# A change to a kernel

A Trainium2 kernel in raw Bass. Each change is traced through the code before it is run; then its result is given, and at the end why.

## The inputs

From the reference program:

~~~python
D_MODEL = 1024
BATCH = 1
SEQ = 256
DEPTH = 2
N_A_LAYERS = DEPTH // 2
N_B_LAYERS = DEPTH - N_A_LAYERS
LRU_WIDTH = D_MODEL
LRU_HEADS = 8
LRU_BLOCK = LRU_WIDTH // LRU_HEADS
CONV_WIDTH = 4
LRU_C = 8.0
ATTN_HEADS = 16
ATTN_HEAD_DIM = 64
ATTN_WIDTH = ATTN_HEADS * ATTN_HEAD_DIM
Q_BLOCK = 128
PEER_HEADS = 8
PEER_NKEYS = 128
PEER_EXPERTS = PEER_NKEYS * PEER_NKEYS
PEER_TOPK = 16
PEER_QDIM = 256
PEER_HALF = PEER_QDIM // 2
PEER_CHUNK = 128
PLE_DIM = 256
EPS = 1e-6
DEPTH_2 = 1
D_ATTN = D_MODEL // 2
HEAD_DIM_A = 64
N_HEADS_A = D_ATTN // HEAD_DIM_A
DILATED_PAIRS = ((128, 1), (512, 4), (2048, 16))
D_REC = D_MODEL - D_ATTN
HGRN_EXPAND = 128
N_HEADS_R = D_REC // HGRN_EXPAND
HEAD_DIM_R = D_REC // N_HEADS_R
HGRN_CHUNK = 32
D_FORGET = N_HEADS_R * HGRN_EXPAND
D_IN = 3 * D_ATTN + 2 * D_FORGET + 2 * D_REC
N_EXPERTS = 32
TOP_K = 4
D_FF = D_MODEL
SWIGLU_LIMIT = 7.0
SWIGLU_ALPHA = 1.702
MOE_BLOCK = 128
_drawn_inputs = setup_inputs
def setup_inputs(seed=0):
    out = dict(first_inputs(seed))
    for name, value in second_inputs(seed + 1).items():
        if name != "x":
            out[name + "_2"] = value
    return out
def setup_inputs(seed=0):
    import zlib
    import numpy as np
    out = dict(_drawn_inputs(seed))
    spreads = {}
    factors = {'a_b_r': 5.425,
     'a_b_i': 5.209,
     'norm_ffn': 2.799,
     'norm_ple': 4.641,
     'hgrn_lb_2': 3.028,
     'hgrn_norm_w_2': 2.674,
     'g_post_ffn_2': 3.97,
     'b_router_2': 2.669,
     'b_gu_2': 8.0,
     'b_down_2': 8.0}
    for name, (base, spread) in spreads.items():
        noise = np.random.default_rng([zlib.crc32(name.encode()), seed]).standard_normal(out[name].shape)
        drawn = base * np.exp(spread * noise) if base else spread * noise
        out[name] = __import__('jax').numpy.asarray(drawn.astype(out[name].dtype))
    for name, factor in factors.items():
        out[name] = (out[name] * factor).astype(out[name].dtype)
    return out
~~~

## The kernel

This version passes the check below. Parts that the changes do not touch are left out, as marked.

~~~python
from contextlib import ExitStack
import numpy as np
import concourse.bass as bass
from concourse import mybir
F32 = mybir.dt.float32
F32R = mybir.dt.float32r
U32 = mybir.dt.uint32
I32 = mybir.dt.int32
ALU = mybir.AluOpType
ACT = mybir.ActivationFunctionType
AX = mybir.AxisListType
P = 128
T = 256
TT = T // P
D = 1024
KC = D // P
EPS = 1e-6
HEADS = 16
PH = 8
NK = 128
TOPK = 16
E2 = 32
DIL_HEADS = 8
REC_HEADS = 4
CHUNK = 32
RING = 2
SLOT = 4096
ROWS = 12
ROW = 2 * D
PAIRS = PH * TT
PICKS = PAIRS * TOPK
BATCH = 4
DIAGS = 8
NEG = -3.0e38
SC = 0.125
STREAM = (
    ("a_in", 4, "AA"), ("a_gates", 1, "A" * 8), ("a_out", 2, "DD"),
    ("peer_q0", 4, "AA"), ("peer_keys0", 1, "A" * 8),
    ("ple_gate0", 2, "AA"), ("ple_proj0", 1, "DDDD"),
    ("kv", 4, "AA"), ("bq", 2, "AA"), ("bo", 2, "DD"),
    ("peer_q1", 4, "AA"), ("peer_keys1", 1, "A" * 8),
    ("ple_gate1", 2, "AA"), ("ple_proj1", 1, "DDDD"),
    ("ada", 12, "D"), ("mix_in", 7, ("AA", "AA", "AA", "DD", "AA", "AA", "DD")), ("mix_out", 2, "DD"),
)
CAP = 64
BLOCKS = E2 + T * 4 // CAP
HALVES = 12
def stream_plan():
    first, ends, engine, nth = {}, [], [], []
    count = {"A": 0, "D": 0}
    for stage, slots, who in STREAM:
        first[stage] = len(ends)
        for s in range(slots):
            for e in (who[s] if isinstance(who, tuple) else who):
                count[e] += 1
                engine.append(e)
                nth.append(count[e])
            ends.append(len(engine))
    return first, ends, engine, nth
VECS = ("norm_mix0", "norm_mix1", "kv_norm", "norm_ffn0", "norm_ffn1", "norm_ple0", "norm_ple1", "final_norm",
        "conv0", "conv1", "conv2", "conv3", "conv_b", "b_r", "b_i", "lam",
        "g_pre_mix", "g_post_mix", "g_pre_ffn", "g_post_ffn", "mix_norm", "c", "lb",
        "ada0", "ada1", "ada2", "ada3", "ada4", "ada5")
V = {n: i for i, n in enumerate(VECS)}
C_MASK, C_TRI, C_ONES, C_NEG, C_CNT, C_REC, C_RESET = 0, 384, 512, 640, 1024, 1408, 1536
C_IOTA32, C_ECOL, C_END = 1792, 1824, 1832
def constant_tables():
# ... lines 68 to 73 left out
    def count(q0, k0):
        d = (q0 + k) - (k0 + q)
        n = ((d >= 0) & (d <= 128)).astype(np.float32)
        n += ((d >= 0) & (d % 4 == 0) & (d <= 512))
        n += ((d >= 0) & (d % 16 == 0) & (d <= 2048))
        return n.astype(np.float32)
    cnt = np.concatenate([count(0, 0), count(128, 0), count(128, 128)], 1)
    neg = np.where(cnt > 0, 0.0, -1e30).astype(np.float32)
    rec = ((k // CHUNK == q // CHUNK) & (k <= q)).astype(np.float32)
    reset = np.tile((np.arange(T) % CHUNK != 0).astype(np.float32), (P, 1))
    iota = np.tile(np.arange(32, dtype=np.float32), (P, 1))
    small = np.concatenate([np.eye(P, dtype=np.float32), np.tile(np.arange(P, dtype=np.float32), (P, 1))], 1)
    ecol = np.tile(np.arange(P, dtype=np.float32)[:, None], (1, 8))
    late = np.concatenate([mask, tri, one, neg, cnt, rec, reset, iota, ecol], 1)
    assert late.shape[1] == C_END
    return small, late
def build(nc, d):
    FIRST, ENDS, TILE_ENGINE, TILE_NTH = stream_plan()
    def tile0(stage):
        s = FIRST[stage]
        return ENDS[s - 1] if s else 0
    with ExitStack() as ctx:
        def sb(name, shape, dt=F32):
            return ctx.enter_context(nc.sbuf_tensor(name, shape, dt))
        def sem(name):
            return ctx.enter_context(nc.semaphore(name))
        ring = sb("ring", [P, RING, SLOT])
        big = sb("big", [P, 32768])
        def region(at, *shape):
            n = int(np.prod(shape))
            v = big[:, at:at + n]
            if len(shape) == 2:
                return v.rearrange("p (a b) -> p a b", a=shape[0])
            if len(shape) == 3:
                return v.rearrange("p (a b c) -> p a b c", a=shape[0], b=shape[1])
            return v
# ... lines 110 to 112 left out
        ident = small[:, 0:P]
        iota = small[:, P:2 * P]
        vecs = sb("vecs", [P, len(VECS), 8])
# ... lines 116 to 126 left out
        picked = sb("picked", [P, 2, TOPK])
        sv = sb("sv", [P, 2, TOPK])
        si = sb("si", [P, 2, TOPK], U32)
        sif = sb("sif", [P, 2, TOPK])
        work = scratch[:, T:2 * T].rearrange("p (a b) -> p a b", a=TOPK)
        cand = scratch[:, 2 * T:3 * T].rearrange("p (a b) -> p a b", a=TOPK)
        cv = sb("cv", [P, TOPK])
        ci = sb("ci", [P, TOPK], U32)
        cab = sb("cab", [P, 2, TOPK], U32)
        cabf = sb("cabf", [P, 2, TOPK])
        tiny = sb("tiny", [P, 16, 8])
        psum = ctx.enter_context(nc.psum_tensor("psum", [P, 8, 512], F32))
        def V8(name):
            return vecs[:, V[name], :]
        hs = region(0, TT, D)
        uv = [region(ROW * r, ROW) for r in range(ROWS)]
# ... lines 143 to 150 left out
        ple_t = region(4096, TT, D)
        pT = region(6144, 2, T)
        xT2 = region(2048, KC, T)
        kT = region(4096, KC, T)
        qbT = region(6144, KC, T)
        v_sb = region(8192, TT, D)
        oT = region(10240, KC, T)
        late = region(12288, C_END)
        w_sb = region(14336, HEADS, 384)
        lm = region(20480, HEADS, 384)
        za = region(26624, 3, 2, 384)
        zl = region(28928, 2, 384)
        row = region(2048, D)
        diag = region(3072, KC, P)
        modv = sb("modv", [P, 48])
        mod_row = region(4096, 6 * D)
        qaT = region(4096, 4, T)
        kaT = region(5120, 4, T)
        va = region(6144, TT, 512)
        qrT = region(7168, 4, T)
        frT = region(8192, 4, T)
        vr = region(9216, TT, 512)
        gr = region(10240, TT, 512)
        ylow = region(16384, TT, D)
        sm = region(18432, 2, 384)
        em = region(19200, 2, 384)
        pmT = region(19968, 2, 384)
        dnum = region(20736, 8, 4)
        sq = region(20768, TT, D)
        hst = region(22816, 24)
        f_ = region(24576, 4, T)
# ... lines 182 to 199 left out
        G = region(11680, TT, E2)
# ... lines 201 to 211 left out
        S = region(14144, TT, CAP)
        E = region(14272, CAP)
        bgu = region(14336, 2 * D)
        row2 = region(16384, D)
        Y = region(16384, 512)
        SGT = region(16896, T)
        SG = region(17152, TT, 2, CAP)
# ... lines 219 to 226 left out
        GB = region(20992, TT, BLOCKS)
# ... lines 228 to 233 left out
        tile_done = sem("tile_done")
        act_took = sem("act_took")
        dve_took = sem("dve_took")
# ... lines 237 to 247 left out
        cond_sig, cond_ready, diag_ready, row_done, row_taken = (
            sem("cond_sig"), sem("cond_ready"), sem("diag_ready"), sem("row_done"), sem("row_taken"))
        mod_turned = sem("mod_turned")
# ... lines 251 to 273 left out
        def _(sp):
            sp.dma_start(h[:], d["x"][0].rearrange("(a p) d -> p a d", p=P)).then_inc(x_loaded, 16)
            def half(n, f, src, words=SLOT):
                at = f * words // 2
                sp.dma_start(ring[:, n % RING, at:at + words // 2], src[:, at:at + words // 2]).then_inc(
                    loaded[2 * (n % RING) + f], 16)
            def load(n, src, words=SLOT):
                b = n - RING
                for f in range(2):
                    if b >= 0 and f == 0:
                        sp.wait_ge(tile_done, ENDS[b])
                    half(n, f, src, words)
            def plain(stage, w):
                for s in range(w.shape[0]):
                    load(FIRST[stage] + s, w[s])
            def peer(l):
                plain(f"peer_q{l}", d["peer_wq"][l])
                load(FIRST[f"peer_keys{l}"], d["keys"][l], words=16 * NK)
                plain(f"ple_gate{l}", d["ple_gate"][l])
                load(FIRST[f"ple_proj{l}"], d["ple_proj"][l], words=2 * D)
            plain("a_in", d["a_in"])
            load(FIRST["a_gates"], d["a_gates"], words=16 * P)
            plain("a_out", d["a_out"])
            peer(0)
            plain("kv", d["kv"])
            plain("bq", d["bq"])
            plain("bo", d["bo"])
            peer(1)
            plain("ada", d["ada"])
            plain("mix_in", d["mix_in"])
            plain("mix_out", d["mix_out"])
            w = d["moe"]
            sp.wait_ge(tile_done, ENDS[FIRST["mix_out"]])
            for r in range(2):
                sp.dma_start(wring[r], w[0, r]).then_inc(w_loaded[r], 16)
            sp.wait_ge(tile_done, ENDS[FIRST["mix_out"] + 1])
            for r in range(2, HALVES):
                sp.dma_start(wring[r], w[0, r]).then_inc(w_loaded[r], 16)
            sp.wait_ge(cell_ready, 1)
            n = sp.value_load(blocks[0:1, 0:1], min_val=E2, max_val=BLOCKS - 1)
            with sp.Fori(0, n - 1) as i:
                sp.wait_ge(cell_ready, i + 1)
                sp.sem_inc(cell_seen, 1)
                e = sp.value_load(cell[0:1, 0:1], min_val=0, max_val=E2 - 1)
# ... lines 318 to 326 left out
        def _(pe):
            def slot_in(n, extra=0, halves=(0, 1)):
                for f in halves:
                    pe.wait_ge(loaded[2 * (n % RING) + f], extra + 16 * (n // RING + 1))
                return ring[:, n % RING, :]
            def bank_free(m):
                if m >= 3:
                    pe.wait_ge(act_took if TILE_ENGINE[m - 3] == "A" else dve_took, TILE_NTH[m - 3])
            def features(stage, s, rhs, free=bank_free, extra=0, n=None):
                n = FIRST[stage] + s if n is None else n
                w = slot_in(n, extra).rearrange("p (k f) -> p k f", k=KC)
                m = ENDS[n] - 2
                for t in range(2):
                    free(m + t)
                    for f in range(2):
                        c = (2 * t + f) * P
                        for k in range(KC):
                            mm = pe.matmul(psum[:, (m + t) % 3, f * T:(f + 1) * T], w[:, k, c:c + P], rhs[:, k, :],
                                           start=(k == 0), stop=(k == KC - 1))
                    mm.then_inc(tile_done, 1)
            def tokens(stage, s, lhs, free=bank_free, extra=0, n=None):
                n = FIRST[stage] + s if n is None else n
                w = slot_in(n, extra).rearrange("p (k f) -> p k f", k=KC)
                m = ENDS[n] - 2
                for t in range(TT):
                    free(m + t)
                    for k in range(KC):
                        mm = pe.matmul(psum[:, (m + t) % 3, :], lhs[:, k, t * P:(t + 1) * P], w[:, k, :],
                                       start=(k == 0), stop=(k == KC - 1))
                    mm.then_inc(tile_done, 1)
            def turn(i, src=hs):
                pe.wait_ge(hs_ready, 2 * (i + 1))
                for b in range(4):
                    for k in range(2):
                        for t in range(TT):
                            c = (2 * b + k) * P
                            mm = pe.transpose(psum[:, 4 + b, k * T + t * P:k * T + (t + 1) * P],
                                              src[:, t, c:c + P], ident)
                    mm.then_inc(turned, 1)
# ... lines 366 to 372 left out
            for g in range(8):
                pe.wait_ge(conv_ready, min(2 * (g % 4) + 2, 8))
                bank_free(m + g)
                for f in range(2):
                    j = 2 * g + f
                    mm = pe.matmul(psum[:, (m + g) % 3, f * T:(f + 1) * T], w[:, j * P:(j + 1) * P],
                                   xc[:, j % 8, :], start=True, stop=True)
                mm.then_inc(tile_done, 1)
            pe.wait_ge(gated_ready, 1)
            for s in range(2):
                tokens("a_out", s, lru[5])
            def peer(l, i):
                turn(i)
                pe.wait_ge(xT_ready, 4 * (i + 1) + 4 * l)
                for s in range(4):
                    features(f"peer_q{l}", s, xT)
                w = slot_in(FIRST[f"peer_keys{l}"])
                m = tile0(f"peer_keys{l}")
                pe.wait_ge(act_took, TILE_NTH[m - 1])
                for g in range(8):
                    bank_free(m + g)
                    for f in range(4):
                        j = 4 * (g % 4) + f
                        mm = pe.matmul(psum[:, (m + g) % 3, f * P:(f + 1) * P], qT[:, j, (g // 4) * P:(g // 4 + 1) * P],
                                       w[:, j * NK:(j + 1) * NK], start=True, stop=True)
                    mm.then_inc(tile_done, 1)
                for t in range(TT):
                    for k in range(KC):
                        mm = pe.transpose(psum[:, 4 + 2 * t + k // 4, (k % 4) * P:(k % 4 + 1) * P],
                                          xT[:, k, t * P:(t + 1) * P], ident)
                mm.then_inc(x_back, 1)
                pe.wait_ge(act_took, TILE_NTH[m + 7])
                for n in range(PICKS):
                    r, t, at = (PICKS * l + n) % ROWS, n // (PICKS // TT), n % (PICKS // TT)
                    pe.wait_ge(gdiag_ready, PICKS * l + n + 1)
                    for c in range(2):
                        mm = pe.matmul(psum[:, 2 * t + c, :], gdiag[:, n % DIAGS, :],
                                       uv[r][:, D + c * 512:D + (c + 1) * 512],
                                       start=(at == 0), stop=(at == PICKS // TT - 1), skip_group_check=True)
                    mm.then_inc(v_done, 1)
            def ple(l, i):
                turn(i)
                pe.wait_ge(xT_ready, 4 * (i + 1) + 4 * l)
                for s in range(2):
                    tokens(f"ple_gate{l}", s, xT)
                pe.wait_ge(p_loaded, 16 * (l + 1))
                w = slot_in(FIRST[f"ple_proj{l}"])[:, 0:2 * D].rearrange("p (k f) -> p k f", k=2)
                m = tile0(f"ple_proj{l}")
                for g in range(4):
                    bank_free(m + g)
                    for k in range(2):
                        mm = pe.matmul(psum[:, (m + g) % 3, :], pT[:, k, (g // 2) * P:(g // 2 + 1) * P],
                                       w[:, k, (g % 2) * 512:(g % 2 + 1) * 512], start=(k == 0), stop=(k == 1))
                    mm.then_inc(tile_done, 1)
            peer(0, 1)
            ple(0, 2)
            turn(3)
            pe.wait_ge(xT_ready, 20)
            for s in range(2):
                features("kv", s, xT)
            for s in range(2, 4):
                tokens("kv", s, xT)
            for s in range(2):
                features("bq", s, xT2)
            pe.wait_ge(act_took, TILE_NTH[tile0("bo") - 1])
            pe.wait_ge(late_loaded, 16)
            for a in range(HEADS):
                if a >= 4:
                    pe.wait_ge(lm_ready, a - 3)
                r = slice(64 * (a % 2), 64 * (a % 2) + 64)
                z = psum[:, 4 + a % 4, 0:384]
                pe.matmul(z[:, 0:256], kT[r, a // 2, 0:128], qbT[r, a // 2, :], start=True, stop=True)
                pe.matmul(z[:, 256:384], kT[r, a // 2, 128:256], qbT[r, a // 2, 128:256], start=True, stop=True,
                          ).then_inc(z_done, 1)
            tri, ones = late[:, C_TRI:C_TRI + P], late[:, C_ONES:C_ONES + P]
            for a in range(HEADS):
                pe.wait_ge(lm_ready, min(a + 13, HEADS))
                if a >= 4:
                    pe.wait_ge(aexp_in, a - 3)
                z = psum[:, 4 + a % 4, 0:384]
                pe.matmul(z[:, 128:256], ones, lm[:, a, 256:384], start=True, stop=False, skip_group_check=True)
                pe.matmul(z, tri, lm[:, a, :], start=False, stop=True, skip_group_check=True).then_inc(suffix_done, 1)
            for c in range(HEADS // 2):
                pe.wait_ge(a_ready, 2 * c + 2)
                if c >= 4:
                    pe.wait_ge(o_taken, c - 3)
                else:
                    pe.wait_ge(aexp_in, HEADS)
                for s in range(2):
                    a = 2 * c + s
                    o = psum[64 * s:64 * s + 64, 4 + c % 4, 0:256]
                    pe.matmul(o[:, 128:256], v_sb[:, 1, a * 64:a * 64 + 64], w_sb[:, a, 256:384],
                              start=True, stop=False, skip_group_check=True)
                    mm = pe.matmul(o, v_sb[:, 0, a * 64:a * 64 + 64], w_sb[:, a, 0:256],
                                   start=False, stop=True, skip_group_check=True)
                mm.then_inc(o_done, 1)
            pe.wait_ge(o_taken, HEADS // 2)
            for s in range(2):
                tokens("bo", s, oT)
            peer(1, 4)
            ple(1, 5)
            def spread(i):
                pe.wait_ge(diag_ready, i + 1)
                for k in range(KC):
                    mm = pe.matmul(psum[:, 4 + k // 4, (k % 4) * P:(k % 4 + 1) * P], late[:, C_ONES:C_ONES + P],
                                   diag[:, k, :], start=True, stop=True)
                mm.then_inc(row_done, 1)
            pe.wait_ge(late_loaded, 32)
            spread(0)
            pe.wait_ge(cond_ready, 1)
            def turn_mod(s):
                pe.wait_ge(dve_took, TILE_NTH[tile0("ada") + s])
                for j in range(4 * s, 4 * s + 4):
                    mm = pe.matmul(psum[:, 3, j:j + 1], mod_row[0:1, j * P:(j + 1) * P], ident[0:1, 0:1],
                                   start=True, stop=True)
                return mm
            for s in range(12):
                n = FIRST["ada"] + s
                m = ENDS[n] - 1
                bank_free(m)
                for k in range(KC):
                    if k % 4 == 0:
                        w = slot_in(n, halves=(k // 4,)).rearrange("p (k f) -> p k f", k=KC)
                    mm = pe.matmul(psum[0:1, m % 3, :], tiny[:, 0, k:k + 1], w[:, k, :], start=(k == 0), stop=(k == KC - 1))
                mm.then_inc(tile_done, 1)
                if s:
                    turn_mod(s - 1)
            turn_mod(11).then_inc(mod_turned, 1)
            turn(6)
            pe.wait_ge(xT_ready, 32)
            for s in range(7):
                (features if s in (0, 1, 3, 4) else tokens)("mix_in", s, xT)
            pe.wait_ge(act_took, TILE_NTH[tile0("mix_in") + 5])
            def dil_scores(a):
                if a >= 2:
                    pe.wait_ge(da_in, a - 1)
                r = slice(64 * (a % 2), 64 * (a % 2) + 64)
                z = psum[:, 4 + a % 2, 0:384]
                pe.matmul(z[:, 0:128], qaT[r, a // 2, 0:128], kaT[r, a // 2, 0:128], start=True, stop=True)
                pe.matmul(z[:, 128:384], qaT[r, a // 2, 128:256], kaT[r, a // 2, :], start=True, stop=True,
                          ).then_inc(da_done, 1)
            dil_scores(0)
            for a in range(DIL_HEADS):
# ... lines 516 to 518 left out
                for j in range(3):
                    mm = pe.transpose(psum[:, 6, j * P:(j + 1) * P], em[:, a % 2, j * P:(j + 1) * P], ident)
                mm.then_inc(da_turned, 1)
                pe.wait_ge(da_copied, a + 1)
                if a:
                    pe.wait_ge(da_taken, a)
                c = slice(a * 64, a * 64 + 64)
                pe.matmul(psum[:, 7, 0:64], pmT[:, a % 2, 0:128], va[:, 0, c], start=True, stop=True)
                pe.matmul(psum[:, 7, 64:128], pmT[:, a % 2, 128:256], va[:, 0, c], start=True, stop=False)
# ... lines 528 to 530 left out
            for a in range(REC_HEADS):
# ... lines 532 to 534 left out
                for t in range(TT):
                    mm = pe.transpose(psum[:, 4, t * P:(t + 1) * P], kd[:, a, t * P:(t + 1) * P], ident)
                mm.then_inc(kdt_done, 1)
                if a:
# ... lines 539 to 609 left out
            def gather():
                for k in range(KC):
                    for t in range(TT):
                        mm = pe.matmul(psum[:, 2, k * CAP:(k + 1) * CAP], hs[:, t, k * P:(k + 1) * P],
                                       S[:, t, :], start=(t == 0), stop=(t == TT - 1))
                mm.then_inc(gather_done, 1)
            def scatter(stop):
                for t in range(TT):
                    for c in range(2):
                        r = slice(CAP * c, CAP * (c + 1))
                        mm = pe.matmul(psum[:, 4 + 2 * t + c, :], SGT[r, t * P:(t + 1) * P], Y[r, :],
                                       start=False, stop=stop, skip_group_check=True)
                return mm
# ... lines 623 to 675 left out
        def _(act):
            act.dma_start(small[:], d["small"]).then_inc(small_loaded, 16)
            act.dma_start(vecs[:], d["vecs"]).then_inc(small_loaded, 16)
            def tile_in(m, plus=0):
                act.wait_ge(tile_done, plus + (m + 1))
                return psum[:, m % 3, :]
            def root(i):
                act.wait_ge(var_ready, i + 1)
                act.activation(std[:], ms[:], ACT.Sqrt).then_inc(std_ready, 1)
            def two(x):
                return x.rearrange("p (a b) -> p a b", a=2)
            act.wait_ge(spl_ready, 1)
            act.activation(tiny[:, 1, :], tiny[:, 0, :], ACT.Exp, scale=-1.0).then_inc(expl_ready, 1)
            root(0)
            m = tile0("a_in")
            for g in range(4):
                act.activation(gy[:, 2 * g:2 * g + 2, :], two(tile_in(m + g)), ACT.Gelu_apprx_tanh).then_inc(act_took, 1)
            act.wait_ge(pads_ready, 1)
            for g in range(4, 8):
                act.activation(xb[:, 2 * g - 8:2 * g - 6, 3:3 + T], two(tile_in(m + g)), ACT.Copy).then_inc(act_took, 1)
            m = tile0("a_gates")
            for g in range(8):
# ... lines 698 to 710 left out
            def peer(l, i):
                root(i)
                m = tile0(f"peer_q{l}")
                for g in range(8):
                    act.activation(qT[:, 2 * g:2 * g + 2, :], two(tile_in(m + g)), ACT.Copy).then_inc(act_took, 1)
                m = tile0(f"peer_keys{l}")
                for g in range(8):
                    act.activation(scores[:, g // 4, 4 * (g % 4):4 * (g % 4) + 4, :],
                                   tile_in(m + g).rearrange("p (a b) -> p a b", a=4), ACT.Copy).then_inc(act_took, 1)
                def exponents(p):
                    act.wait_ge(gexp_in, PAIRS * l + p + 1)
                    x = gexp[:, p * TOPK:(p + 1) * TOPK]
                    act.activation(x, x, ACT.Exp).then_inc(gexp_out, 1)
                exponents(0)
                exponents(1)
                for p in range(PAIRS):
                    for b in range(TOPK // BATCH):
                        at, nth_batch = p * TOPK + b * BATCH, (PICKS * l + p * TOPK) // BATCH + b
                        cols = slice(at, at + BATCH)
                        act.wait_ge(dots_ready, nth_batch + 1)
                        act.activation(gelu[:, cols], dots[:, cols], ACT.Gelu_apprx_tanh).then_inc(gelu_ready, 1)
                        act.wait_ge(gated_act, nth_batch + 1)
                        for n in range(at, at + BATCH):
                            if n >= DIAGS:
                                act.wait_ge(v_done, PICKS * l + n - DIAGS + 1)
                            act.activation(gdiag[:, n % DIAGS, :], ident, ACT.Copy,
                                           scale=gated[:, n:n + 1]).then_inc(gdiag_ready, 1)
                    if p + 2 < PAIRS:
                        exponents(p + 2)
            def ple(l, i):
                act.wait_ge(v_done, PICKS * (l + 1))
                act.dma_start(pT, d["pT"][l]).then_inc(p_loaded, 16)
                act.dma_start(late, d["late"]).then_inc(late_loaded, 16)
                root(i)
                m = tile0(f"ple_gate{l}")
                for g in range(4):
                    act.activation(gate_sb[:, g % 2, (g // 2) * 512:(g // 2 + 1) * 512], tile_in(m + g),
                                   ACT.Sigmoid).then_inc(act_took, 1)
            peer(0, 1)
            ple(0, 2)
            root(3)
            m = tile0("kv")
            for g in range(4):
                act.activation(kT[:, 2 * g:2 * g + 2, :], two(tile_in(m + g)), ACT.Copy).then_inc(act_took, 1)
            for g in range(4, 8):
                act.activation(v_sb[:, g % 2, (g - 4) // 2 * 512:(g - 4) // 2 * 512 + 512], tile_in(m + g),
                               ACT.Copy).then_inc(act_took, 1)
            m = tile0("bq")
            for g in range(4):
                act.activation(qbT[:, 2 * g:2 * g + 2, :], two(tile_in(m + g)), ACT.Copy).then_inc(act_took, 1)
            for a in range(HEADS):
                act.wait_ge(z_done, a + 1)
                if a >= 2:
                    act.wait_ge(lm_ready, a - 1)
                z = psum[:, 4 + a % 4, 0:384]
                act.activation(za[:, 0, a % 2, :], z, ACT.Abs).then_inc(zabs_ready, 1)
                act.wait_ge(zabs_ready, 2 * a + 1)
                act.activation(za[:, 1, a % 2, :], za[:, 0, a % 2, :], ACT.Exp, scale=-SC).then_inc(zabs_ready, 1)
                act.wait_ge(zabs_ready, 2 * a + 2)
                act.activation(zl[:, a % 2, :], za[:, 1, a % 2, :], ACT.Ln, bias=1.0).then_inc(zlog_ready, 1)
            for a in range(HEADS):
                act.wait_ge(aexp_in, a + 1)
                act.activation(w_sb[:, a, :], w_sb[:, a, :], ACT.Exp).then_inc(aexp_out, 1)
            for c in range(HEADS // 2):
                act.wait_ge(o_done, c + 1)
                act.activation(oT[:, c, :], psum[:, 4 + c % 4, 0:256], ACT.Copy).then_inc(o_taken, 1)
            peer(1, 4)
            ple(1, 5)
            act.activation(tiny[:, 1, :], V8("c"), ACT.Sigmoid).then_inc(cond_sig, 1)
            root(6)
            root(7)
            m = tile0("mix_in")
            for g in range(2):
                act.activation(qaT[:, 2 * g:2 * g + 2, :], two(tile_in(m + g)), ACT.Copy).then_inc(act_took, 1)
            for g in range(2):
                act.activation(kaT[:, 2 * g:2 * g + 2, :], two(tile_in(m + 2 + g)), ACT.Copy).then_inc(act_took, 1)
            for g in range(2):
                act.activation(va[:, g, :], tile_in(m + 4 + g), ACT.Copy).then_inc(act_took, 1)
            for g in range(2):
                act.activation(qrT[:, 2 * g:2 * g + 2, :], two(tile_in(m + 6 + g)), ACT.Sigmoid).then_inc(silu_sig, 1)
            for g in range(2):
                act.activation(frT[:, 2 * g:2 * g + 2, :], two(tile_in(m + 8 + g)), ACT.Sigmoid).then_inc(act_took, 1)
            for g in range(2):
                act.activation(vr[:, g, :], tile_in(m + 10 + g), ACT.Copy).then_inc(act_took, 1)
            for g in range(2):
                act.activation(gr[:, g, :], tile_in(m + 12 + g), ACT.Sigmoid).then_inc(silu_sig, 1)
            for a in range(DIL_HEADS):
                act.wait_ge(da_in, a + 1)
# ... lines 799 to 803 left out
            act.wait_ge(lb_in, 1)
            act.activation(tiny[:, 3, 0:4], tiny[:, 2, 0:4], ACT.Sigmoid).then_inc(lb_sig, 1)
            act.wait_ge(f_ready, 1)
            act.activation(b_, f_, ACT.Ln).then_inc(logf_ready, 1)
# ... lines 808 to 827 left out
            with act.Fori(0, n) as i:
                act.wait_ge(gate_taken, i + 1)
                act.activation(sig, g1, ACT.Sigmoid, scale=1.702).then_inc(sig_ready, 1)
                act.wait_ge(gather_done, i + 2)
                act.activation(xgT, psum[:, 2, :].rearrange("p (a b) -> p a b", a=KC), ACT.Copy).then_inc(x_taken, 1)
# ... lines 833 to 841 left out
        def _(dve):
            def tile_in(m, plus=0):
                dve.wait_ge(tile_done, plus + (m + 1))
                return psum[:, m % 3, :]
            def two(x):
                return x.rearrange("p (a b) -> p a b", a=2)
            def wide(v, n):
                return v.unsqueeze(2).to_broadcast([P, v.shape[1], n])
            def scales(i, src):
                for t in range(TT):
                    dve.tensor_tensor_reduce(out=hs[:, t, :], in0=src[:, t, :], in1=src[:, t, :], scale=1.0, scalar=0.0,
                                             op0=ALU.mult, op1=ALU.add, accum_out=ss[:, t:t + 1])
                dve.drain()
                dve.tensor_scalar(ms[:], ss[:], 1.0 / D, EPS, ALU.mult, ALU.add).then_inc(var_ready, 1)
                dve.wait_ge(std_ready, i + 1)
                dve.reciprocal(rstd[:], std[:])
                dve.drain()
            def scaled():
                for t in range(TT):
                    dve.tensor_scalar(hs[:, t, :], h[:, t, :], rstd[:, t:t + 1], None, ALU.mult).then_inc(hs_ready, 1)
            def gains(i, gain, gain2=None, shift=None):
                for b in range(4):
                    dve.wait_ge(turned, 4 * i + b + 1)
                    x = two(psum[:, 4 + b, :])
                    o = xT[:, 2 * b:2 * b + 2, :]
                    if gain2 is not None:
                        dve.tensor_tensor(xT2[:, 2 * b:2 * b + 2, :], x, wide(gain2[:, 2 * b:2 * b + 2], T), ALU.mult)
                    j = dve.tensor_tensor(o, x, wide(gain[:, 2 * b:2 * b + 2], T), ALU.mult)
                    if shift is None:
                        j.then_inc(xT_ready, 1)
                if gain2 is not None:
                    dve.drain().then_inc(xT_ready, 4)
                if shift is not None:
                    dve.drain()
                    for b in range(4):
                        o = xT[:, 2 * b:2 * b + 2, :]
                        dve.tensor_tensor(o, o, wide(shift[:, 2 * b:2 * b + 2], T), ALU.add).then_inc(xT_ready, 1)
# ... lines 879 to 881 left out
            dve.drain()
            dve.tensor_tensor(t0, nl, V8("lam"), ALU.max).then_inc(spl_ready, 1)
            dve.memset(xb[:, :, 0:3], 0.0).then_inc(pads_ready, 1)
            dve.wait_ge(expl_ready, 1)
# ... lines 886 to 901 left out
            dve.drain()
            dve.scalar_tensor_tensor(tiny[:, 6, :], pl, 8.0, nl, ALU.mult, ALU.add).then_inc(spl_ready, 1)
            dve.wait_ge(x_loaded, 16)
            scales(0, h)
            scaled()
            gains(0, V8("norm_mix0"))
            for g in range(4):
                dve.wait_ge(act_took, 5 + g)
                for j in range(4):
# ... lines 911 to 919 left out
                    if j < 3:
                        dve.drain()
            dve.wait_ge(act_took, TILE_NTH[tile0("a_gates") + 7])
            dve.wait_ge(conv_ready, 8)
            dve.tensor_tensor(lru[4], lru[1], xc, ALU.mult)
# ... lines 925 to 940 left out
            def add_to_residual(stage):
                m = tile0(stage)
                for g in range(4):
                    x = tile_in(m + g)
                    o = h[:, g % 2, (g // 2) * 512:(g // 2 + 1) * 512]
                    dve.tensor_tensor(o, o, x, ALU.add).then_inc(dve_took, 1)
                dve.drain()
            add_to_residual("a_out")
            def peer(l, i):
# ... lines 950 to 955 left out
                def best16(vals, idx, src, spare):
                    dve.max(vals[:, 0:8], src)
                    dve.drain()
                    dve.max_index(idx[:, 0:8], vals[:, 0:8], src)
                    dve.match_replace(out=spare, in_to_replace=vals[:, 0:8], in_values=src, imm_value=NEG)
                    dve.drain()
                    yield 1
                    dve.max(vals[:, 8:16], spare)
                    dve.drain()
                    dve.max_index(idx[:, 8:16], vals[:, 8:16], spare)
# ... lines 966 to 1006 left out
                for p in range(2):
                    dve.wait_ge(act_took, TILE_NTH[tile0(f"peer_keys{l}") + p // 2])
                    for _ in topk(p):
                        pass
                dve.wait_ge(act_took, TILE_NTH[tile0(f"peer_keys{l}") + 7])
                dve.wait_ge(x_back, l + 1)
                for p in range(PAIRS):
# ... lines 1014 to 1021 left out
                    for s in range(TOPK):
# ... lines 1023 to 1034 left out
                        if s % BATCH == BATCH - 1:
                            cols = slice(n + 1 - BATCH, n + 1)
                            dve.wait_ge(gelu_ready, g // BATCH + 1)
                            dve.scalar_tensor_tensor(gated[:, cols], gelu[:, cols], total, gexp[:, cols],
# ... lines 1039 to 1045 left out
            def ple(l, i):
                scales(i, h)
                scaled()
                gains(i, V8(f"norm_ple{l}"))
                m = tile0(f"ple_proj{l}")
                dve.wait_ge(act_took, TILE_NTH[m - 1])
                for g in range(4):
                    c = slice((g % 2) * 512, (g % 2 + 1) * 512)
                    dve.tensor_tensor(ple_t[:, g // 2, c], tile_in(m + g), gate_sb[:, g // 2, c],
                                      ALU.mult).then_inc(dve_took, 1)
                dve.drain()
                dve.tensor_tensor(h[:], h[:], ple_t, ALU.add)
                dve.drain()
            peer(0, 1)
            ple(0, 2)
            scales(3, h)
            scaled()
            gains(3, V8("kv_norm"), gain2=V8("norm_mix1"))
            dve.wait_ge(late_loaded, 16)
            mask = late[:, C_MASK:C_MASK + 384]
            for a in range(HEADS):
                z = psum[:, 4 + a % 4, 0:384]
                dve.wait_ge(zlog_ready, a + 1)
                pos = za[:, 2, a % 2, :]
                dve.tensor_scalar(pos, z, SC, 0.0, ALU.mult, ALU.max)
                dve.drain()
                dve.tensor_tensor(pos, pos, zl[:, a % 2, :], ALU.add)
                dve.drain()
                dve.scalar_tensor_tensor(w_sb[:, a, :], z, SC, pos, ALU.mult, ALU.subtract)
                dve.tensor_tensor(lm[:, a, :], pos, mask, ALU.mult)
                dve.drain().then_inc(lm_ready, 1)
            def masked(a):
                dve.wait_ge(aexp_out, a + 1)
                dve.tensor_tensor(w_sb[:, a, :], w_sb[:, a, :], mask, ALU.mult).then_inc(a_ready, 1)
            for a in range(HEADS):
                dve.wait_ge(suffix_done, a + 1)
                dve.tensor_tensor(w_sb[:, a, :], w_sb[:, a, :], psum[:, 4 + a % 4, 0:384],
                                  ALU.subtract).then_inc(aexp_in, 1)
                if a:
                    masked(a - 1)
            masked(HEADS - 1)
            add_to_residual("bo")
            peer(1, 4)
            ple(1, 5)
            def spread(i, vec, row=row):
                for k in range(KC):
                    j = dve.tensor_scalar(diag[:, k, :], ident, vec[:, k:k + 1], None, ALU.mult)
                j.then_inc(diag_ready, 1)
                dve.wait_ge(row_done, i + 1)
                dve.tensor_copy(row.rearrange("p (a b) -> p a b", a=2), psum[:, 4:6, :])
                dve.drain()
            dve.wait_ge(late_loaded, 32)
            spread(0, V8("final_norm"))
            scales(6, h)
            for t in range(TT):
                dve.scalar_tensor_tensor(h[:, t, :], h[:, t, :], rstd[:, t:t + 1], row, ALU.mult, ALU.mult)
            dve.wait_ge(cond_sig, 1)
            dve.tensor_tensor(tiny[:, 0, :], tiny[:, 1, :], V8("c"), ALU.mult).then_inc(cond_ready, 1)
            m = tile0("ada")
            avec = vecs[:, V["ada0"]:V["ada0"] + 6, :].rearrange("p a b -> p (a b)")
            for g in range(12):
                x = tile_in(m + g)
                dve.tensor_copy(mod_row[0:1, g * 512:(g + 1) * 512], x[0:1, :]).then_inc(dve_took, 1)
            dve.wait_ge(mod_turned, 1)
            dve.tensor_tensor(modv[:], psum[:, 3, 0:48], avec, ALU.add)
            dve.drain()
            shift_m, scale_m, gate_m, shift_f, scale_f, gate_f = (modv[:, 8 * i:8 * i + 8] for i in range(6))
            gm, gf, rm, rf = (tiny[:, i, :] for i in (9, 10, 11, 12))
            dve.scalar_tensor_tensor(gm, scale_m, 1.0, V8("g_pre_mix"), ALU.add, ALU.mult)
            dve.scalar_tensor_tensor(gf, scale_f, 1.0, V8("g_pre_ffn"), ALU.add, ALU.mult)
            dve.tensor_tensor(rm, gate_m, V8("g_post_mix"), ALU.mult)
            dve.tensor_tensor(rf, gate_f, V8("g_post_ffn"), ALU.mult)
            dve.drain()
            scales(7, h)
            scaled()
            gains(6, gm, shift=shift_m)
            m = tile0("mix_in")
            for g in range(2):
                dve.wait_ge(silu_sig, g + 1)
                o = qrT[:, 2 * g:2 * g + 2, :]
                dve.tensor_tensor(o, o, two(psum[:, (m + 6 + g) % 3, :]), ALU.mult).then_inc(dve_took, 1)
            for g in range(2):
                dve.wait_ge(silu_sig, g + 3)
                o = gr[:, g, :]
                dve.tensor_tensor(o, o, psum[:, (m + 12 + g) % 3, :], ALU.mult).then_inc(dve_took, 1)
            neg, cnt = late[:, C_NEG:C_NEG + 384], late[:, C_CNT:C_CNT + 384]
            for a in range(DIL_HEADS):
                dve.wait_ge(da_done, a + 1)
# ... lines 1134 to 1140 left out
                dve.wait_ge(da_exp, a + 1)
                for t, c in ((0, slice(0, 128)), (1, slice(128, 384))):
                    dve.tensor_tensor_reduce(out=y[:, c], in0=y[:, c], in1=cnt[:, c], scale=1.0, scalar=0.0,
                                             op0=ALU.mult, op1=ALU.add, accum_out=dnum[:, a, 2 + t:3 + t])
# ... lines 1145 to 1148 left out
                dve.tensor_tensor(ylow[:, :, a * 64:a * 64 + 64], two(psum[:, 7, 0:128]), wide(dnum[:, a, 2:4], 64),
                                  ALU.mult).then_inc(da_taken, 1)
            dve.tensor_tensor(tiny[:, 2, 0:4], V8("lb")[:, 0:4], V8("lb")[:, 4:8], ALU.subtract).then_inc(lb_in, 1)
            dve.wait_ge(lb_sig, 1)
            dve.tensor_scalar(tiny[:, 4, 0:4], tiny[:, 3, 0:4], -1.0, 1.0, ALU.mult, ALU.add)
            dve.drain()
            dve.wait_ge(act_took, TILE_NTH[tile0("mix_in") + 11])
            for a in range(REC_HEADS):
                i = dve.tensor_scalar(f_[:, a, :], frT[:, a, :], tiny[:, 4, a:a + 1], tiny[:, 3, a:a + 1],
# ... lines 1158 to 1230 left out
            m = tile0("mix_out")
            for g in range(4):
                dve.tensor_copy(ysb[:, g % 2, (g // 2) * 512:(g // 2 + 1) * 512], tile_in(m + g)).then_inc(dve_took, 1)
            dve.drain()
            spread(1, rm)
            scales(8, ysb)
            def add_row_scaled(src, out):
                for t in range(TT):
                    dve.scalar_tensor_tensor(src[:, t, :], src[:, t, :], rstd[:, t:t + 1], row, ALU.mult, ALU.mult)
                dve.drain()
                for t in range(TT):
                    i = dve.tensor_tensor(out[:, t, :], h[:, t, :], src[:, t, :], ALU.add)
                    if out is hs:
                        i.then_inc(y_ready, 1)
                dve.drain()
# ... lines 1246 to 1389 left out
def _columns(w, width=512):
    k, n = w.shape
    return np.ascontiguousarray(
        w.reshape(k // P, P, n // width, width).transpose(2, 1, 0, 3)).reshape(n // width, P, k // P * width)
def _vec(v):
    return v.reshape(-1, 8, P).transpose(2, 0, 1)
def kernel(**inputs):
# ... lines 1397 to 1434 left out
    d = {k: nc.dram_tensor(f"in_{k}", v.shape, F32, kind="ExternalInput").ap() for k, v in out.items()}
    d["out"] = nc.dram_tensor("out_0", (1, T, D), F32, kind="ExternalOutput").ap()
# ... lines 1437 to 1440 left out
~~~

## The check

Each version is built for the chip and then run in the instruction-level simulator with its race detector on. The run must end, and the outputs must be finite and agree with the reference within bounds. A version can fail by a data race, a semaphore race, a deadlock, NaN or inf, wrong values, a read of memory that it has not written, or a refusal by the build. The simulator fills memory that was never written with NaN and refuses most reads of bytes that still belong to an earlier tile.

## Change 1, to the kernel above

~~~diff
--- before.py
+++ after.py
@@ -37,10 +37,10 @@
     ("a_in", 4, "AA"), ("a_gates", 1, "A" * 8), ("a_out", 2, "DD"),
     ("peer_q0", 4, "AA"), ("peer_keys0", 1, "A" * 8),
     ("ple_gate0", 2, "AA"), ("ple_proj0", 1, "DDDD"),
-    ("kv", 4, "AA"), ("bq", 2, "AA"), ("bo", 2, "DD"),
+    ("kv", 4, "AA"), ("bq", 2, "AA"), ("ada", 12, "D"), ("bo", 2, "DD"),
     ("peer_q1", 4, "AA"), ("peer_keys1", 1, "A" * 8),
     ("ple_gate1", 2, "AA"), ("ple_proj1", 1, "DDDD"),
-    ("ada", 12, "D"), ("mix_in", 7, ("AA", "AA", "AA", "DD", "AA", "AA", "DD")), ("mix_out", 2, "DD"),
+    ("mix_in", 7, ("AA", "AA", "AA", "DD", "AA", "AA", "DD")), ("mix_out", 2, "DD"),
 )
 CAP = 64
 BLOCKS = E2 + T * 4 // CAP
@@ -163,7 +163,8 @@
         row = region(2048, D)
         diag = region(3072, KC, P)
         modv = sb("modv", [P, 48])
-        mod_row = region(4096, 6 * D)
+        cond = sb("cond", [P, KC, 32])
+        mod_rows = sb("mod_rows", [P, 2, 512])
         qaT = region(4096, 4, T)
         kaT = region(5120, 4, T)
         va = region(6144, TT, 512)
@@ -297,9 +298,9 @@
             peer(0)
             plain("kv", d["kv"])
             plain("bq", d["bq"])
+            plain("ada", d["ada"])
             plain("bo", d["bo"])
             peer(1)
-            plain("ada", d["ada"])
             plain("mix_in", d["mix_in"])
             plain("mix_out", d["mix_out"])
             w = d["moe"]
@@ -436,6 +437,24 @@
                 features("bq", s, xT2)
             pe.wait_ge(act_took, TILE_NTH[tile0("bo") - 1])
             pe.wait_ge(late_loaded, 16)
+            pe.wait_ge(cond_ready, 1)
+            def condition(s):
+                n = FIRST["ada"] + s
+                m = ENDS[n] - 1
+                bank_free(m)
+                for k in range(KC):
+                    if k % 4 == 0:
+                        w = slot_in(n, halves=(k // 4,)).rearrange("p (k f) -> p k f", k=KC)
+                    g = slice(32 * (k % 4), 32 * (k % 4) + 32)
+                    mm = pe.matmul(psum[g, m % 3, :], cond[:, k, :], w[:, k, :], start=(k < 4), stop=(k >= 4),
+                                   skip_group_check=True)
+                mm.then_inc(tile_done, 1)
+            def turn_condition(s):
+                pe.wait_ge(dve_took, TILE_NTH[tile0("ada") + s])
+                for j in range(4):
+                    mm = pe.matmul(psum[:, 3, 4 * s + j:4 * s + j + 1], mod_rows[:, s % 2, j * P:(j + 1) * P],
+                                   late[:, C_ONES:C_ONES + 1], start=True, stop=True)
+                mm.then_inc(mod_turned, 1)
             for a in range(HEADS):
                 if a >= 4:
                     pe.wait_ge(lm_ready, a - 3)
@@ -444,6 +463,11 @@
                 pe.matmul(z[:, 0:256], kT[r, a // 2, 0:128], qbT[r, a // 2, :], start=True, stop=True)
                 pe.matmul(z[:, 256:384], kT[r, a // 2, 128:256], qbT[r, a // 2, 128:256], start=True, stop=True,
                           ).then_inc(z_done, 1)
+                if a >= 5:
+                    turn_condition(a - 5)
+                if a >= 4:
+                    condition(a - 4)
+            turn_condition(11)
             tri, ones = late[:, C_TRI:C_TRI + P], late[:, C_ONES:C_ONES + P]
             for a in range(HEADS):
                 pe.wait_ge(lm_ready, min(a + 13, HEADS))
@@ -479,25 +503,6 @@
                 mm.then_inc(row_done, 1)
             pe.wait_ge(late_loaded, 32)
             spread(0)
-            pe.wait_ge(cond_ready, 1)
-            def turn_mod(s):
-                pe.wait_ge(dve_took, TILE_NTH[tile0("ada") + s])
-                for j in range(4 * s, 4 * s + 4):
-                    mm = pe.matmul(psum[:, 3, j:j + 1], mod_row[0:1, j * P:(j + 1) * P], ident[0:1, 0:1],
-                                   start=True, stop=True)
-                return mm
-            for s in range(12):
-                n = FIRST["ada"] + s
-                m = ENDS[n] - 1
-                bank_free(m)
-                for k in range(KC):
-                    if k % 4 == 0:
-                        w = slot_in(n, halves=(k // 4,)).rearrange("p (k f) -> p k f", k=KC)
-                    mm = pe.matmul(psum[0:1, m % 3, :], tiny[:, 0, k:k + 1], w[:, k, :], start=(k == 0), stop=(k == KC - 1))
-                mm.then_inc(tile_done, 1)
-                if s:
-                    turn_mod(s - 1)
-            turn_mod(11).then_inc(mod_turned, 1)
             turn(6)
             pe.wait_ge(xT_ready, 32)
             for s in range(7):
@@ -748,6 +753,7 @@
                                    ACT.Sigmoid).then_inc(act_took, 1)
             peer(0, 1)
             ple(0, 2)
+            act.activation(tiny[:, 1, :], V8("c"), ACT.Sigmoid).then_inc(cond_sig, 1)
             root(3)
             m = tile0("kv")
             for g in range(4):
@@ -776,7 +782,6 @@
                 act.activation(oT[:, c, :], psum[:, 4 + c % 4, 0:256], ACT.Copy).then_inc(o_taken, 1)
             peer(1, 4)
             ple(1, 5)
-            act.activation(tiny[:, 1, :], V8("c"), ACT.Sigmoid).then_inc(cond_sig, 1)
             root(6)
             root(7)
             m = tile0("mix_in")
@@ -1061,6 +1066,11 @@
             scales(3, h)
             scaled()
             gains(3, V8("kv_norm"), gain2=V8("norm_mix1"))
+            dve.memset(cond[:], 0.0)
+            dve.wait_ge(cond_sig, 1)
+            dve.drain()
+            dve.tensor_tensor(cond[:, :, 0:1], tiny[:, 1, :].unsqueeze(2), V8("c").unsqueeze(2),
+                              ALU.mult).then_inc(cond_ready, 1)
             dve.wait_ge(late_loaded, 16)
             mask = late[:, C_MASK:C_MASK + 384]
             for a in range(HEADS):
@@ -1074,6 +1084,21 @@
                 dve.scalar_tensor_tensor(w_sb[:, a, :], z, SC, pos, ALU.mult, ALU.subtract)
                 dve.tensor_tensor(lm[:, a, :], pos, mask, ALU.mult)
                 dve.drain().then_inc(lm_ready, 1)
+                if 2 <= a < 14:
+                    s = a - 2
+                    if s >= 2:
+                        dve.wait_ge(mod_turned, s - 1)
+                    dve.tensor_copy(mod_rows[:, s % 2, :], tile_in(tile0("ada") + s)).then_inc(dve_took, 1)
+            dve.wait_ge(mod_turned, 12)
+            avec = vecs[:, V["ada0"]:V["ada0"] + 6, :].rearrange("p a b -> p (a b)")
+            dve.tensor_tensor(modv[:], psum[:, 3, 0:48], avec, ALU.add)
+            dve.drain()
+            shift_m, scale_m, gate_m, shift_f, scale_f, gate_f = (modv[:, 8 * i:8 * i + 8] for i in range(6))
+            gm, gf, rm, rf = (tiny[:, i, :] for i in (9, 10, 11, 12))
+            dve.scalar_tensor_tensor(gm, scale_m, 1.0, V8("g_pre_mix"), ALU.add, ALU.mult)
+            dve.scalar_tensor_tensor(gf, scale_f, 1.0, V8("g_pre_ffn"), ALU.add, ALU.mult)
+            dve.tensor_tensor(rm, gate_m, V8("g_post_mix"), ALU.mult)
+            dve.tensor_tensor(rf, gate_f, V8("g_post_ffn"), ALU.mult)
             def masked(a):
                 dve.wait_ge(aexp_out, a + 1)
                 dve.tensor_tensor(w_sb[:, a, :], w_sb[:, a, :], mask, ALU.mult).then_inc(a_ready, 1)
@@ -1099,22 +1124,6 @@
             scales(6, h)
             for t in range(TT):
                 dve.scalar_tensor_tensor(h[:, t, :], h[:, t, :], rstd[:, t:t + 1], row, ALU.mult, ALU.mult)
-            dve.wait_ge(cond_sig, 1)
-            dve.tensor_tensor(tiny[:, 0, :], tiny[:, 1, :], V8("c"), ALU.mult).then_inc(cond_ready, 1)
-            m = tile0("ada")
-            avec = vecs[:, V["ada0"]:V["ada0"] + 6, :].rearrange("p a b -> p (a b)")
-            for g in range(12):
-                x = tile_in(m + g)
-                dve.tensor_copy(mod_row[0:1, g * 512:(g + 1) * 512], x[0:1, :]).then_inc(dve_took, 1)
-            dve.wait_ge(mod_turned, 1)
-            dve.tensor_tensor(modv[:], psum[:, 3, 0:48], avec, ALU.add)
-            dve.drain()
-            shift_m, scale_m, gate_m, shift_f, scale_f, gate_f = (modv[:, 8 * i:8 * i + 8] for i in range(6))
-            gm, gf, rm, rf = (tiny[:, i, :] for i in (9, 10, 11, 12))
-            dve.scalar_tensor_tensor(gm, scale_m, 1.0, V8("g_pre_mix"), ALU.add, ALU.mult)
-            dve.scalar_tensor_tensor(gf, scale_f, 1.0, V8("g_pre_ffn"), ALU.add, ALU.mult)
-            dve.tensor_tensor(rm, gate_m, V8("g_post_mix"), ALU.mult)
-            dve.tensor_tensor(rf, gate_f, V8("g_post_ffn"), ALU.mult)
             dve.drain()
             scales(7, h)
             scaled()
~~~

### Trace

1. The hunks in order.
   - STREAM: `ada` (12 slots, D) moves between `bq` and `bo`.
   - SBUF: `mod_row` goes; `cond` [P,8,32] and `mod_rows` [P,2,512] arrive.
   - SP: the `ada` loads move before `bo`.
   - PE: `condition` writes `psum[g, m % 3]`, `turn_condition` writes bank 3; both are interleaved with the 16 score heads. The old `ada` loop goes.
   - ACT: the Sigmoid of `c` into `tiny[:, 1]` moves after `ple(0, 2)`.
   - DVE: `cond` fill, 12 copies into `mod_rows`, `modv` and `tiny` 9 to 12 are moved earlier; the old block goes.

2. Stream numbering. SP order is kv, bq, ada, bo, peer, the same as STREAM, so `load` and `slot_in` agree on n, parity and counts. Each load waits `ENDS[n-2]`. In `condition`, k=0 waits for half 0 and k=4 for half 1; half 0 holds k 0 to 3. The increment comes after k=7, so the slot is reloaded only after both halves were used.

3. Which waits change meaning through the new neighbours? `pe.wait_ge(act_took, TILE_NTH[tile0("bo") - 1])` formerly named the last bq tile: A count 8+8+8+8+4+8+4 = 48. Now that tile is the last ada tile, engine D: a_out 4, ple_proj0 4, ada 12, count 20. The wait is `act_took >= 20`, met long before. It no longer protects `qbT`.

4. Does a score matmul then read `qbT` too early? Call the bq tiles b0 to b3. Before b3, `bank_free` waits for b0's ACT count, 45. b0 fills `qbT[:, 0:2]`, and all kv copies have lower counts. Heads 0 to 3 use chunks `a // 2` = 0 and 1, covered by b0. Head 4 uses chunk 2, from b1, and first waits `lm_ready >= 1`. That comes from DVE after `zlog_ready >= 1`, from ACT's Ln of head 0, which stands behind the copies of b1, b2 and b3 in ACT's queue.

5. Queue position alone is weaker than completion, so this link needs a basis. The Trainium skill's TensorE and PSUM pages call ScalarE strict FIFO, with an increment attached to an engine instruction firing on completion. Between b3's copy and that Ln stand Abs and Exp, each awaited through `zabs_ready`. Head 4 and later heads are therefore behind the writes. `v_sb` is read only after `a_ready`, further down the same chain. The weakened wait leaves no exposed read, though by a narrow margin.

6. Banks 4 to 7 at head 0: gains(3) read them, and PE waited `xT_ready` 20 before kv. That is closed.

7. Arithmetic of `condition`. `cond[:, k, :]` has 32 columns, column 0 holding silu(c), the rest 0 from the memset. Output partitions start at 0, 32, 64 and 96, all column tile positions. k=0..3 start quadrants 0..3; k=4..7 add to the same quadrants. Does the start of quadrant 1 spoil quadrant 0's pending sum? The Trainium skill's PSUM page gives the clear as bank × written quadrants, and groups in different quadrants are independent. Rows 0, 32, 64 and 96 hold four partial sums, all others zero. All 128 rows are written, so the full DVE copy reads no unwritten memory.

8. `turn_condition`: `mod_rows[:, s % 2, j*P...]` against a ones column sums the 128 rows, giving column 4s+j of bank 3. For s=11, j=3 that is 47, matching `modv`'s 48. Each is a complete one-matmul group; a start clears bits, not data. The ones are in `late`, awaited at 16, and its reload is in `ple(1)`.

9. Is `cond` ordered? The memset is followed by `wait_ge(cond_sig, 1)` and a drain before column 0 is written; the increment follows and PE waits for it. ACT raises `cond_sig` before root(3), while DVE reaches that wait after scales(3), so there is no cycle. Old readers of `tiny[:, 1]` are at the beginning.

10. Deadlock, by hand. PE head 4: needs `lm_ready` 1, runs condition(0), whose bank needs b1. DVE head 2 then takes ada 0. PE head 5 waits for that copy in turn_condition(0); DVE reaches it after heads 0 to 2, whose scores exist. Middle, PE head 10: turn(5) needs the copy of s=5, done by DVE at head 7, with condition(5) issued at PE head 9 and turn(3) at head 8. DVE's wait there is `mod_turned >= 4`, met by turns 0 to 3. Last, PE head 15: turn(10), condition(11); DVE head 13 copies s=11 after `mod_turned` 10; turn(11) follows the loop. Then DVE gets 12 and goes on to the suffix phase.

11. Bank safety: condition(s) waits for tile m-3, at s=3 the copy of s=0. The two `mod_rows` halves are rewritten after turn(s-2). DVE reads bank 3 only after all 12 turns. `bo` waits through `bank_free` for ada tiles on `dve_took`, in DVE's order of ada then bo.

12. Removed block: PE `turn(6)` still waits `hs_ready` 14, which comes after DVE's row copy from banks 4 and 5. Mix_in tiles now wait for ple_proj1's D tiles. The drain before `scales(7, h)` remains. ACT's `qaT` write follows `xT_ready` 32, hence the last `ple_t` read.

13. Values kept longer: `modv` is in its own buffer and `tiny` 9 to 12 must survive peer(1) and ple(1). The printed parts write neither; parts of peer and topk are left out. The mix_in waits at +5 and +11 still name A tiles.

14. Space: growth is 1024 + 4096 = 5120 bytes per partition. The buffers of left-out lines prevent a total.

15. No printed line gives a fault. The riskiest access is head 4's read of `qbT[:, 2]` after the emptied `act_took` wait; `pe.wait_ge(lm_ready, a - 3)` closes it, with `bank_free` of b3 covering heads 0 to 3. What is left is unseen space and unseen uses of `tiny`. The forecast is a pass.

Verdict before the run: it passes the check (chance of passing: 81 in 100).

### Result

The version passed the check. It also gave the right result on a Trainium2 chip.

## Why change 1 passed

A near version failed with a data race:

~~~text
RaceCondition: Single-core race (core 0)
READ(h) without proper synchronization with prior op WRITE(h) which is DVE instruction #2420, but this READ is only synchronized with DVE instructions through #2419.
Prior Instruction I-9379 : DVE TensorScalarPtr out=[dt.float32@h_set:[[2048, 128], [1, 1024]]] in=[dt.float32@h_set:[[2048, 128], [1, 1024]], dt.float32@rstd_set:[[2, 128], [1, 1]], dt.float32@big_set+2048:[[32768, 128], [1, 1024]]] op0=AluOpType.mult reverse0=False op1=AluOpType.mult reverse1=False apply_transpose=False is_tensor_scalar_addr=False is_scalar_tensor_tensor=True is_tensor_tensor_scan=False negate_second_output=False 
[cut]
~~~

From that version to this one:

~~~diff
--- before.py
+++ after.py
@@ -1125,4 +1125,5 @@
             for t in range(TT):
                 dve.scalar_tensor_tensor(h[:, t, :], h[:, t, :], rstd[:, t:t + 1], row, ALU.mult, ALU.mult)
+            dve.drain()
             scales(7, h)
             scaled()
~~~

The delicate place is the seam left by the removed `ada` block. Two `dve.scalar_tensor_tensor(h[:, t, :], h[:, t, :], rstd[:, t:t + 1], row, ...)` instructions rewrite `h`, and `scales(7, h)` then reads it on the same engine. Before the change, the `modv` work with its own `dve.drain()` stood between them, and a second drain followed the products `gm` to `rf`. The change moves that work earlier but keeps the last `dve.drain()` directly before `scales(7, h)`, and that line orders the reads behind the writes.

The near version differs only in lacking this drain. Its message names the prior write, I-9379: a DVE TensorScalarPtr with output `h_set`, scalar `rstd_set` and input `big_set+2048`, which is `row`. Its output has no offset, so it is likely the `t = 0` write. The cut message does not print the reader, likely the first `tensor_tensor_reduce` of `scales(7, h)`.

The rule comes from the message: program order on DVE does not synchronize a read with a prior write. The Trainium skill says likewise that the DRAIN after each op does not make a same-engine read-after-write safe. It also reports that one intervening DVE op removed the staleness it measured, and the `t = 1` write likely stands between here, so harm on a chip without the drain is unclear (not run).

The trace in hindsight. The forecast was right. The deciding line appears only in step 12, "The drain before `scales(7, h)` remains", which is true but does not name the hazard on `h`. Step 15 ranked the `qbT` read as riskiest instead; its closure by `lm_ready` holds. Recounted: 48 A tiles through `bq`, 20 D tiles through `ada`, `hs_ready` 14, `xT_ready` 32 and 5120 added bytes all agree. The pass settles the open space total for this build, and no fault arose from the left-out uses of `tiny` behind steps 9 and 13. The correct chip run is further evidence for the sums gathered by quadrant in step 7.

To carry over. When a block between a DVE write and a later DVE read of the same buffer is moved away, check that a drain or a completion wait still stands between the two, since that block may have held the only one.
